# A change to a kernel

A Trainium2 kernel in raw Bass. Each change is traced through the code before it is run; then its result is given, and at the end why.

## The inputs

From the reference program:

~~~python
D_MODEL = 1024
BATCH = 1
SEQ = 256
DEPTH = 2
HEAD_DIM = 64
BLOCK = 128
A_Q_HEADS = 8
A_KV_HEADS = 2
A_GROUP = A_Q_HEADS // A_KV_HEADS
A_WINDOW = 128
B_HEADS = 8
C_HEADS = 16
C_PATTERNS = ((128, 1), (512, 4), (2048, 16))
MEM_LEN = 256
X_HEADS = 4
X_HEAD_DIM = D_MODEL // X_HEADS
D_FF = 2816
RMS_EPS = 1e-6
A_Q_W = A_Q_HEADS * HEAD_DIM
A_KV_W = A_KV_HEADS * HEAD_DIM
B_W = B_HEADS * HEAD_DIM
EVEN_IN = A_Q_W + 2 * A_KV_W + 3 * B_W
EVEN_MIX = A_Q_W + B_W
ODD_IN = 3 * C_HEADS * HEAD_DIM
ODD_MIX = C_HEADS * HEAD_DIM
EPS = 1e-6
A_HEADS = 8
A_DHEAD = 64
A_QK = A_HEADS * 2 * A_DHEAD
A_V = A_HEADS * 2 * A_DHEAD
Q_BLOCK = 128
M_HEADS = 8
M_DQK = 64
M_DV = 128
M_QK = M_HEADS * M_DQK
M_V = M_HEADS * M_DV
CONV_K = 4
CHUNK = 64
F_BIAS_OFFSET = 3.0
FFN_SCALE = 0.5
SPLIT_SIZES = [A_QK, A_QK, A_V, M_QK, M_QK, M_V, M_V, M_HEADS, M_HEADS, 2 * D_MODEL]
SPLIT_IDX = [int(v) for v in np.cumsum(SPLIT_SIZES)[:-1]]
C_IN = int(sum(SPLIT_SIZES))
def setup_inputs(seed=0):
    out = dict(first_inputs(seed))
    for name, value in second_inputs(seed + 1).items():
        if name != "x":
            out[name + "_2"] = value
    return out
def setup_inputs(seed=0):
    import zlib
    import numpy as np
    out = dict(_drawn_inputs(seed))
    spreads = {}
    factors = {'ffn1_norm': 2.839,
     'ev_q_gain': 8.0,
     'ev_k_gain': 8.0,
     'od_q_gain': 8.0,
     'od_k_gain': 8.0,
     'xa_norm': 8.0,
     'xa_mem_norm': 7.409,
     'xa_q_gain': 8.0,
     'xa_k_gain': 8.0,
     'ffn2_norm': 3.619,
     'attn_lam_q1_2': 34.71,
     'conv_b_2': 32.739,
     'igate_b_2': 200.0,
     'gate_b_2': 64.0,
     'ffn2_norm_post_2': 19.989,
     'ev_sinks': 8.0,
     'ffn1_norm_pre_2': 8.0,
     'ffn1_norm_post_2': 8.0,
     'mix_norm_pre_2': 5.994,
     'attn_lam_q2_2': 7.668,
     'attn_lam_k2_2': 8.0,
     'attn_norm_w_2': 8.0,
     'fgate_b_2': 4.374,
     'mlstm_norm_w_2': 8.0,
     'mix_norm_post_2': 8.0,
     'ffn2_norm_pre_2': 5.098}
    for name, (base, spread) in spreads.items():
        noise = np.random.default_rng([zlib.crc32(name.encode()), seed]).standard_normal(out[name].shape)
        drawn = base * np.exp(spread * noise) if base else spread * noise
        out[name] = __import__('jax').numpy.asarray(drawn.astype(out[name].dtype))
    for name, factor in factors.items():
        out[name] = (out[name] * factor).astype(out[name].dtype)
    return out
~~~

## The kernel

This version passes the check below. Parts that the changes do not touch are left out, as marked.

~~~python
import math
from contextlib import ExitStack
import numpy as np
import concourse.bass as bass
from concourse import mybir
F32 = mybir.dt.float32
F32R = mybir.dt.float32r
ALU = mybir.AluOpType
ACT = mybir.ActivationFunctionType
AX = mybir.AxisListType
P = 128
D = 1024
T = 256
C = D // P
DFF = 2816
FJ = DFF // P
HD = 64
EPS = 1e-6
FAR = -1e30
RAW = 4
RING = 6
# ... lines 22 to 83 left out
class Tally:
    def __init__(self):
        self.count = {}
    def next(self, sem, k=1):
        self.count[sem] = self.count.get(sem, 0) + k
        return self.count[sem]
    def so_far(self, sem):
        return self.count.get(sem, 0)
def build(nc, stream_d, x_d, mem_d, vec_d, con_d, biasa_d, biasc_d, heads_d, out_d, stages=STAGES):
    total = sum(TILES[s] for s, _ in stages)
    with ExitStack() as ctx:
        def sb(name, shape, dt=F32):
            return ctx.enter_context(nc.sbuf_tensor(name, shape, dt))
        def sem(name):
            return ctx.enter_context(nc.semaphore(name))
# ... lines 99 to 113 left out
        sq = score[:, :, :, :].rearrange("p a b (c t) -> p (a b c) t", t=T)
        pt = sb("pt", [P, 2, 2 * T])
        rt = sb("rt", [P, 2, 2 * T])
        rstd = {"x": sb("rstd_x", [P, T]), "m": sb("rstd_m", [P, T])}
# ... lines 118 to 121 left out
        w_hi = sb("w_hi", [P, RING, D], F32R)
        w_lo = sb("w_lo", [P, RING, D], F32R)
# ... lines 124 to 138 left out
        n_consts = 8
        x_updates = C * len(stages)
        bank = [ctx.enter_context(nc.psum_tensor(f"bank{i}", [P, 512], F32)) for i in range(8)]
# ... lines 142 to 147 stand in the diff
        halves = con[:, CON["halves"]:CON["halves"] + 32]
        pairs_of, whole_of = (con[:, CON[name]:CON[name] + P] for name in ("pairs", "whole"))
        ident = con[:, CON["ident"]:CON["ident"] + P]
        after = con[:, CON["after"]:CON["after"] + P]
# ... lines 152 to 154 left out
        def gain(name, c=0):
            return vec[:, VEC[name] + c:VEC[name] + c + 1]
        def acc(c):
            return bank[c // 2][:, (c % 2) * T:(c % 2 + 1) * T]
        raw_loaded = [sem(f"raw_loaded{i}") for i in range(RAW)]
        hi_split, lo_split, tile_mm, acc_done = sem("hi_split"), sem("lo_split"), sem("tile_mm"), sem("acc_done")
        gate_read, up_read, first_scaled = sem("gate_read"), sem("up_read"), sem("first_scaled")
        silu_done, hmul_done, hhi_done, hlo_done = sem("silu_done"), sem("hmul_done"), sem("hhi_done"), sem("hlo_done")
        x_ready, sq_made, sq_first, sq_second = sem("x_ready"), sem("sq_made"), sem("sq_first"), sem("sq_second")
        ss_ready, root_ready, rstd_ready = sem("ss_ready"), sem("root_ready"), sem("rstd_ready")
        norm_hi, norm_lo, mem_hi, mem_lo = sem("norm_hi"), sem("norm_lo"), sem("mem_hi"), sem("mem_lo")
        rcol_mm, rcol_ready = sem("rcol_mm"), sem("rcol_ready")
        w_evac, v_ready = sem("w_evac"), sem("v_ready")
        hsq, hss, hroot, hrecip, h_bc, qk_ready = (sem("hsq"), sem("hss"), sem("hroot"), sem("hrecip"), sem("h_bc"),
                                                   sem("qk_ready"))
        s_mm, max_done, exp_done, recip_done = sem("s_mm"), sem("max_done"), sem("exp_done"), sem("recip_done")
        p_ready, a_part, a_ready = sem("p_ready"), sem("a_part"), sem("a_ready")
        tr_done, pt_ready = sem("tr_done"), sem("pt_ready")
        o_done, o_hi, o_lo, o_out = sem("o_done"), sem("o_hi"), sem("o_lo"), sem("o_out")
        zb_mm, zb_ready, tb_ready, sp_ready = sem("zb_mm"), sem("zb_ready"), sem("tb_ready"), sem("sp_ready")
        af_mm, e_ready, ex_ready, ab_ready = sem("af_mm"), sem("e_ready"), sem("ex_ready"), sem("ab_ready")
        g_x, g_sp, g_rows, gcol_mm, gcol_ready = (sem("g_x"), sem("g_sp"), sem("g_rows"), sem("gcol_mm"),
                                                  sem("gcol_ready"))
        conv_ready, silu_qk = sem("conv_ready"), sem("silu_qk")
        mb_mm, st_mm, d_ready, wt_ready, eb_ready = (sem("mb_mm"), sem("st_mm"), sem("d_ready"), sem("wt_ready"),
                                                     sem("eb_ready"))
# ... lines 181 to 187 stand in the diff
        act_step, dve_step, pool_step, out_done = sem("act_step"), sem("dve_step"), sem("pool_step"), sem("out_done")
        def groups_of(kind):
            if kind == "even":
# ... lines 191 to 205 left out
        def bias_of(kind, i):
            if kind == "mix":
# ... lines 208 to 318 left out
        def _(sp):
# ... lines 320 to 335 left out
            for c in range(C):
                sp.wait_ge(x_ready, x_updates - C + c + 1)
# ... lines 338 to 340 left out
        def _(pe):
# ... lines 342 to 348 left out
            v_out = [None]
            tail_out = {}
            stat_read = [0]
# ... lines 352 to 357 stand in the diff
                pe.wait_ge(hi_split, n + 1)
                pe.wait_ge(lo_split, n + 1)
            def w_tile(n, slot, out, hi, lo, ready=None):
                wait_split(n)
                for c in range(C):
                    if ready:
                        ready(c)
                    wh, wl = w_hi[:, slot, c * P:(c + 1) * P], w_lo[:, slot, c * P:(c + 1) * P]
                    mm(out, wh, hi[:, c, :], c == 0, False)
                    mm(out, wh, lo[:, c, :], False, False)
                    last = mm(out, wl, hi[:, c, :], False, c == C - 1)
                return last.then_inc(tile_mm, 1)
# ... lines 370 to 376 left out
            def three(buf, tiles, where):
                k, n = turn[0] % 2, at[0]
                outs = [bank[i] for i in where or (W_BANKS[k], W_BANKS[1 - k], T_BANK)]
                hi, lo = act_of[buf]
                ready = fresh.pop(buf)
# ... lines 382 to 398 left out
            def w_next(buf, read_by, where=None):
# ... lines 400 to 404 left out
                w_tile(at[0], at[0] % RING, out[:, 0:T], *act_of[buf], fresh.pop(buf, None))
                at[0] += 1
            def v_half(buf, half):
# ... lines 408 to 410 left out
                hi, lo = act_of[buf]
                assert buf not in fresh
                wait_split(at[0])
                slot = at[0] % RING
                for e in range(4):
                    c = 4 * half + e
                    wh, wl = w_hi[:, slot, e * T:(e + 1) * T], w_lo[:, slot, e * T:(e + 1) * T]
                    for b in range(2):
                        o, tok = out[:, b * T:(b + 1) * T], slice(b * P, b * P + P)
                        mm(o, hi[:, c, tok], wh, c == 0 and b == 0, False, True)
                        mm(o, lo[:, c, tok], wh, False, False, True)
                        last = mm(o, hi[:, c, tok], wl, False, c == C - 1, True)
                last.then_inc(tile_mm, 1)
                at[0] += 1
# ... lines 425 to 430 stand in the diff
                mm(bank[stat][:, 0:T], ones, sq[:, 0, :], True, False)
                pe.wait_ge(sq_second, t.next(sq_second))
# ... lines 433 to 438 stand in the diff
                pe.wait_ge(sq_made, t.next(sq_made))
                last = mm(bank[STAT][:, 0:T], ones, sq[:, c, :], c == 0, c == C - 1)
                if c == C - 1:
                    last.then_inc(ss_ready, 1)
            def each(s):
                base = t.so_far(s)
                t.next(s, C)
# ... lines 446 to 451 stand in the diff
                base = k * FJ
                n0 = at[0]
                ready = each(norm_lo)
                def first_three():
                    outs = [*gate_up_of(0, after_mixer), gate_up_of(1, after_mixer)[0]]
                    for i in range(3):
                        wait_split(n0 + i)
                    for c in range(C):
                        ready(c)
                        for i in range(3):
                            slot = (n0 + i) % RING
                            wh, wl = w_hi[:, slot, c * P:(c + 1) * P], w_lo[:, slot, c * P:(c + 1) * P]
                            mm(outs[i], wh, hi[:, c, :], c == 0, False, True)
                            mm(outs[i], wh, lo[:, c, :], False, False, True)
                            last = mm(outs[i], wl, hi[:, c, :], False, c == C - 1, True)
                            if c == C - 1:
                                last.then_inc(tile_mm, 1)
                def gate_up(n, slot, j, J):
                    for part, freed in ((0, gate_read), (1, up_read)):
                        pe.wait_ge(freed, J - 1)
                        w_tile(n + part, (slot + part) % RING, gate_up_of(j, False)[part], hi, lo)
                def down(n, slot, jj, J, first=False, final=False):
                    wait_split(n)
                    pe.wait_ge(hlo_done, J + 1)
                    for c in range(C):
                        out = acc(c)
# ... lines 478 to 482 left out
                            last.then_inc(acc_done, 1)
                    last.then_inc(tile_mm, 1)
# ... lines 485 to 492 stand in the diff
                gate_up(n0 + 7, (s0 + 1) % RING, 3, base + 3)
                down(n0 + 9, (s0 + 3) % RING, 1, base + 1)
                with pe.Fori(0, (FJ - 4) // 2) as i:
                    for u in range(2):
                        n, slot, J = i * 6 + (n0 + 10 + 3 * u), (s0 + 10 + 3 * u) % RING, i * 2 + (base + 4 + u)
                        gate_up(n, slot, 4 + u, J)
                        down(n + 2, (slot + 2) % RING, u, J - 2)
                for j in (FJ - 2, FJ - 1):
# ... lines 501 to 509 stand in the diff
                    w_next(u[0], w_evac, *u[3:])
# ... lines 511 to 517 stand in the diff
                    for half in range(2):
                        v_half(u[0], half)
                    v_of[u[3]] = t.so_far(v_ready)
# ... lines 521 to 523 left out
                elif kind == "stat":
                    pe.wait_ge(hroot, t.so_far(hroot))
                    sum_squares()
                elif kind == "col":
                    pe.wait_ge(rstd_ready, t.so_far(rstd_ready))
                    for b in range(2):
                        last = mm(bank[COL_BANK][:, b:b + 1], rstd[u[0]][0:1, b * P:(b + 1) * P], ones[0:1, 0:1], True, True)
# ... lines 531 to 538 left out
            def head_sums(name, i, layer, a, b):
# ... lines 540 to 542 left out
                if pair == 0:
                    pe.wait_ge(root_ready, t.so_far(root_ready))
# ... lines 545 to 590 left out
            def attention(kind, layer):
# ... lines 592 to 653 left out
                def outputs(tile, c0, c1):
                    hi, lo = act_of["a" if kind == "xa" else "b"]
# ... lines 656 to 782 left out
            def mixer(kind, layer):
# ... lines 784 to 805 left out
                if kind != "mix":
# ... lines 807 to 809 left out
                    for _ in range(C - 3):
                        w_next("b", x_ready)
# ... lines 812 to 815 left out
                fresh["b"] = pairs(first_part)
# ... lines 817 to 822 left out
                fresh["b"] = lambda c: pe.wait_ge(sp_lo, merged + c + 1)
                for k in range(C):
                    w_next("b", y_ready)
# ... lines 826 to 828 left out
                t.next(x_ready, C)
            previous = "ffn"
            for stage, index in stages:
                if stage == "ffn":
                    ffn(index, previous != "ffn")
# ... lines 834 to 844 stand in the diff
            spread_of = []
            att = [None]
            qk_of = {}
# ... lines 848 to 850 left out
            def chain(ins):
                ins.then_inc(act_step, 1)
                act.wait_ge(act_step, t.next(act_step))
            def split(m, raw_slot, slot, count_raw, used=True):
                act.wait_ge(raw_loaded[raw_slot], count_raw)
                if used:
                    act.wait_ge(tile_mm, m - (RING - 1))
                nc.scalar.copy(w_hi[:, slot, :], raw[:, raw_slot, :]).then_inc(hi_split, 1)
            def split_to(m):
                while done[0] < min(m, total):
                    n = done[0]
                    split(n, n % RAW, n % RING, 16 * (n // RAW + 1), n >= RING)
                    done[0] += 1
            def next_tile():
                split_to(at[0] + AHEAD + 1)
                at[0] += 1
            def root(out, factor, e, stat=STAT):
# ... lines 868 to 873 stand in the diff
                if t.so_far(act_step):
                    act.wait_ge(act_step, t.so_far(act_step))
                nc.scalar.activation(warmed[:, :], one[:, :], f).then_inc(act_step, 1)
# ... lines 877 to 882 stand in the diff
                    high(high_of["a"], x[:, c, :], name, c, norm_hi)
                    square(c, x[:, c, :])
            def ffn(k, following, after_mixer):
                base, n0 = k * FJ, at[0]
# ... lines 887 to 892 left out
                def step(u, n, J, splits):
# ... lines 894 to 897 left out
                    if splits:
                        splits(2)
# ... lines 900 to 906 stand in the diff
                split_to(n0 + 7)
                h_high(0, base)
                split_to(n0 + 8)
                silu(1, first_scaled, 3 * k + 3)
                h_high(1, base + 1)
                first = n0 + 4 + AHEAD
                rounds = (FJ - 2) // 4
                if n0 + FFN_TILES == total:
                    rounds -= 1
                with act.Fori(0, rounds) as i:
                    for u in range(4):
                        def splits(e, u=u):
                            m = first + 3 * u + e
                            split(i * 12 + m, m % RAW, m % RING, i * (16 * (12 // RAW)) + 16 * (m // RAW + 1))
                        step(u % 2, i * 12 + (n0 + 4 + 3 * u), i * 4 + (base + 2 + u), splits)
                done[0] = first + 12 * rounds
                for j in range(2 + 4 * rounds, FJ):
                    split_to(n0 + 3 * j + 1 + AHEAD)
                    step(j % 2, n0 + 3 * j - 2, base + j, None)
# ... lines 926 to 928 left out
                if following or k >= 4:
                    warm(ACT.Sqrt)
                if k >= 4:
                    for g in range(C // 2):
                        if g < 3:
                            act.wait_ge(acc_done, t.so_far(acc_done) - 2 + g)
                        else:
# ... lines 936 to 942 stand in the diff
                if kind == "w":
                    next_tile()
                    evac_of[u[2]] = t.next(w_evac)
                    turn[0] += len(u) == 3
# ... lines 947 to 953 stand in the diff
                    turn[0] += 0 if u[3] else 2
                elif kind in ("v", "vh"):
# ... lines 956 to 964 left out
                    for b in range(2):
                        nc.scalar.activation(dst[:, b, T * i:T * i + T], out[:, b * T:(b + 1) * T], ACT.Copy,
                                             scale=rcol[norm][:, b:b + 1]).then_inc(v_ready, 1)
# ... lines 968 to 972 left out
                elif kind == "stat":
                    root(rstd[u[0]][:, :], 1.0 / D, 0)
# ... lines 975 to 998 left out
            def head_squares(name, i, layer, a, b):
# ... lines 1000 to 1010 left out
                if a == b:
                    chain(nc.scalar.activation(s[:, 0, :], z[:, a, :], ACT.Square))
                    nc.scalar.activation(s[:, 1, :], z[:, a, :], ACT.Square).then_inc(hsq, 1)
                else:
                    nc.scalar.activation(s, z[:, a:a + 2, :], ACT.Square).then_inc(hsq, 1)
            def head_root(name, i, layer, a, b):
                _, wide, _, factor, e = head_norm_of(name, i, layer)
# ... lines 1018 to 1031 left out
                nc.scalar.activation(rt[0:rows, n % 2, 0:T], bank[STAT][0:rows, 0:T], ACT.Sqrt, bias=eps[0:rows, e:e + 1],
                                     scale=factor).then_inc(hroot, 1)
            def attention(kind, layer):
# ... lines 1035 to 1041 left out
                def exps(g):
                    if g >= 2:
                        act.wait_ge(recip_done, base[recip_done] + g - 1)
                    for m, (_, _, _, head) in enumerate(groups[g]["maps"]):
                        k = 2 * (g % 2) + m
                        act.wait_ge(max_done, base[max_done] + nm * g + m + 1)
                        if kind == "even":
                            nc.scalar.activation(es[:, k, :], nmx[:, k, :], ACT.Exp,
                                                 bias=gain("sinks", head)).then_inc(act_step, 1)
                            t.next(act_step)
                        for b, (lo, hi) in enumerate(spans(kind)):
                            p = score[:, g % 2, m, lo:hi]
                            source, sign = (bank[2 * (g % 2)][:, lo:hi], 1.0) if kind == "xa" else (p, -1.0)
# ... lines 1055 to 1118 left out
            def lstm(layer):
# ... lines 1120 to 1124 left out
                for h in range(8):
# ... lines 1126 to 1131 left out
                    nc.scalar.activation(w, w, ACT.Exp, scale=-1.0).then_inc(wt_ready, 1)
# ... lines 1133 to 1141 left out
            def merge_gates(layer, c0, c1):
                for c in range(c0, c1):
                    nc.scalar.activation(z[:, 32 + c, :], z[:, 32 + c, :], ACT.Sigmoid,
                                         bias=gain(f"gateb{layer}", c)).then_inc(gate_ready, 1)
            def mixer(kind, layer, following):
# ... lines 1147 to 1194 left out
                for k in range(C):
                    next_tile()
                    out = bank[W_BANKS[(turn[0] + k) % 2]][:, 0:T]
# ... lines 1198 to 1204 stand in the diff
            act.wait_ge(dve_step, n_consts)
            act.wait_ge(gain_loaded, 16)
            for c in range(C):
# ... lines 1208 to 1214 left out
            previous = "ffn"
            for (stage, index), following in zip(stages, gains_after(stages)):
                if stage == "ffn":
                    ffn(index, following, previous != "ffn")
# ... lines 1219 to 1229 stand in the diff
            att = [None]
            def chain(ins):
                ins.then_inc(dve_step, 1)
                dve.wait_ge(dve_step, t.next(dve_step))
            def minus(out, a, hi):
                return nc.vector.tensor_tensor(out, a, hi.bitcast(F32), ALU.subtract)
# ... lines 1236 to 1238 left out
            def split_to(m):
                while done[0] < min(m, total):
                    split(done[0], done[0] % RAW, done[0] % RING)
# ... lines 1242 to 1245 left out
            def factors(r, own=None):
                dve.wait_ge(root_ready, t.next(root_ready))
                if own:
                    nc.vector.reciprocal(r, r).then_inc(rstd_ready, 1)
                    dve.wait_ge(rstd_ready, t.next(rstd_ready))
                else:
                    chain(nc.vector.reciprocal(r, r))
            def low(hi, lo, source, name, c, made, signal):
                dve.wait_ge(made, t.next(made))
                nc.vector.scalar_tensor_tensor(lo[:, c, :], source, gain(name, c), hi[:, c, :].bitcast(F32),
                                               ALU.mult, ALU.subtract).then_inc(signal, 1)
            def add_squares():
                base = t.so_far(sq_made)
                t.next(sq_made, C)
                for c in range(C // 2 + 1, C):
                    dve.wait_ge(sq_made, base + c + 1)
                    ins = nc.vector.tensor_tensor(sq[:, C // 2, :], sq[:, C // 2, :], sq[:, c, :], ALU.add)
# ... lines 1263 to 1277 stand in the diff
                def add(c):
                    dve.wait_ge(dve_step, base + c + 1)
                    nc.vector.tensor_tensor(x[:, c, :], temp[:, c, :], x[:, c, :], ALU.add).then_inc(x_ready, 1)
# ... lines 1281 to 1293 stand in the diff
                def gate_scale(j, n):
                    dve.wait_ge(tile_mm, n + 1)
                    nc.vector.tensor_tensor(sil[:, j % 2, :], gate_up_of(j, after_mixer)[0], r, ALU.mult)\
                        .then_inc(gate_read, 1)
                def up_scale(j, n):
                    dve.wait_ge(tile_mm, n + 1)
                    nc.vector.tensor_tensor(hmid[:, j % 2, :], gate_up_of(j, after_mixer)[1], r, ALU.mult)\
                        .then_inc(up_read, 1)
                def raw_copy(out, source, n, signal):
                    dve.wait_ge(tile_mm, n + 1)
                    nc.vector.tensor_copy(out, source).then_inc(signal, 1)
                def rescale(part, signal, count):
                    dve.wait_ge(signal, count)
                    nc.vector.tensor_tensor(part, part, r, ALU.mult).then_inc(first_scaled, 1)
                def product(jj, J, ready=up_read, count=None):
                    dve.wait_ge(ready, count or J + 1)
                    dve.wait_ge(silu_done, J + 1)
                    nc.vector.tensor_tensor(hmid[:, jj, :], sil[:, jj, :], hmid[:, jj, :], ALU.mult)\
# ... lines 1312 to 1326 left out
                split_to(n0 + 5)
                raw_copy(sil[:, 0, :], gate_up_of(0, after_mixer)[0], n0, gate_read)
                raw_copy(hmid[:, 0, :], gate_up_of(0, after_mixer)[1], n0 + 1, up_read)
                raw_copy(sil[:, 1, :], gate_up_of(1, after_mixer)[0], n0 + 2, gate_read)
# ... lines 1331 to 1333 left out
                split_to(n0 + 6)
                product(0, base, first_scaled, 3 * k + 2)
                rescale(sil[:, 1, :], gate_read, base + 2)
                up_scale(1, n0 + 3)
                h_low(0, base)
                split_to(n0 + 7)
# ... lines 1340 to 1345 stand in the diff
                    rounds -= 1
                with dve.Fori(0, rounds) as i:
                    for u in range(4):
                        def splits(e, u=u):
                            m = first + 3 * u + e
                            split(i * 12 + m, m % RAW, m % RING)
                        step(u % 2, i * 12 + (n0 + 4 + 3 * u), i * 4 + (base + 2 + u), splits)
                done[0] = first + 12 * rounds
                for j in range(2 + 4 * rounds, FJ):
                    split_to(n0 + 3 * j + 1 + AHEAD)
# ... lines 1356 to 1362 stand in the diff
                        if c < 6:
                            dve.wait_ge(acc_done, t.so_far(acc_done) + c // 2 + 1)
                        else:
                            dve.wait_ge(tile_mm, at[0])
                        residual(c, acc(c), 0.5)
                        x_low(following, c - 1)
                    x_low(following, C - 1)
                t.next(acc_done, 3)
                t.next(x_ready, C)
            def unit(kind, *u):
                if kind == "w":
# ... lines 1374 to 1376 left out
                    nc.vector.tensor_tensor(z[:, tile, :], out[:, 0:T], rstd[norm][:, :], ALU.mult).then_inc(w_evac, 1)
# ... lines 1378 to 1380 left out
                elif kind == "trio":
                    _, norm, tiles, where = u
# ... lines 1383 to 1388 stand in the diff
                        if i == 2:
                            next_tile()
                        nc.vector.tensor_tensor(z[:, tile, :], outs[i][:, 0:T], rstd[norm][:, :], ALU.mult).then_inc(w_evac, 1)
# ... lines 1392 to 1404 left out
                elif kind == "stat":
                    factors(rstd[u[0]][:, :], True)
# ... lines 1407 to 1425 left out
            def head_reciprocal(name, i, layer, a, b):
# ... lines 1427 to 1431 left out
                nc.vector.reciprocal(r, r).then_inc(hrecip, 1)
# ... lines 1433 to 1437 left out
                nc.vector.scalar_tensor_tensor(z[:, a, :], z[:, a, :], gains[0], r, ALU.mult, ALU.mult).then_inc(dve_step, 1)
                t.next(dve_step)
                nc.vector.scalar_tensor_tensor(z[:, b, :], z[:, b, :], gains[1], r, ALU.mult, ALU.mult).then_inc(qk_ready, 1)
                t.next(qk_ready)
            def head_scale(name, layer, group):
# ... lines 1443 to 1447 left out
                for p, (i, a, b) in enumerate(group):
                    gains = head_norm_of(name, i, layer)[2]
                    for e, tile in enumerate((a,) if a == b else (a, b)):
                        r = outs[2 * p + e][:, 0:T] if len(outs) == 4 else outs[e][:, p * T:(p + 1) * T]
                        last = nc.vector.scalar_tensor_tensor(z[:, tile, :], z[:, tile, :], gains[e], r, ALU.mult, ALU.mult)
                        if e == 0 and a != b:
                            last.then_inc(dve_step, 1)
# ... lines 1455 to 1457 left out
            def attention(kind, layer):
# ... lines 1459 to 1464 left out
                def biased(g):
                    for m, (_, _, _, head) in enumerate(groups[g]["maps"]):
# ... lines 1467 to 1469 left out
                        if kind == "xa":
                            chain(nc.vector.tensor_reduce(mx[:, k, :], src.rearrange("p (b n) -> p b n", b=2), AX.X, ALU.max))
                            nc.vector.tensor_scalar(nmx[:, k, :], mx[:, k, :], -1.0, None, ALU.mult).then_inc(max_done, 1)
# ... lines 1473 to 1475 left out
                        for b, (lo, hi) in enumerate(spans(kind)):
# ... lines 1477 to 1480 left out
                            if b == 0:
                                last.then_inc(dve_step, 1)
                                t.next(dve_step)
                        last.then_inc(max_done, 1)
                def reciprocals(g):
                    k = 2 * (g % 2)
                    dve.wait_ge(exp_done, base[exp_done] + nm * (g + 1))
                    sums, out = rs[:, k:k + nm, :], rr[:, k:k + nm, :]
# ... lines 1489 to 1495 left out
                def combine(g):
                    dve.wait_ge(a_part, base[a_part] + g + 1)
                    dve.wait_ge(recip_done, base[recip_done] + g + 1)
                    for b, (lo, hi) in enumerate(spans(kind)):
                        p0, p1 = (score[:, g % 2, m, lo:hi] for m in range(2))
                        last = nc.vector.scalar_tensor_tensor(p0, p0, rr[:, 2 * (g % 2), b:b + 1], p1, ALU.mult, ALU.add)
                        if b == 0:
                            last.then_inc(dve_step, 1)
# ... lines 1504 to 1534 left out
            def stick():
# ... lines 1536 to 1544 left out
                for g in range(4):
# ... lines 1546 to 1549 left out
                    nc.vector.tensor_tensor(cb[:, pair, :], tb[:, pair, :], two, ALU.mult).then_inc(sp_ready, 1)
# ... lines 1551 to 1555 left out
                for g in range(4):
                    dve.wait_ge(ex_ready, t.next(ex_ready))
                    pair = slice(2 * g, 2 * g + 2)
                    nc.vector.tensor_tensor(zb[:, pair, :], zb[:, pair, :], two, ALU.mult).then_inc(ab_ready, 1)
# ... lines 1560 to 1562 left out
            def gates(layer, step):
                xf, e, g, m = hmid[0:8, 0, :], hmid[0:8, 1, :], sil[0:8, 0, :], sil[0:8, 1, :]
                if step == 0:
                    dve.wait_ge(w_evac, t.so_far(w_evac))
                    chain(nc.vector.tensor_copy(xf, z[32:40, 48, :]))
                    nc.vector.tensor_scalar(xf, xf, vec[0:8, VEC[f"fb{layer}"]:VEC[f"fb{layer}"] + 1], -1.0,
                                            ALU.add, ALU.mult).then_inc(g_x, 1)
# ... lines 1570 to 1593 left out
            def lstm(layer):
# ... lines 1595 to 1597 left out
                def distance(h):
# ... lines 1599 to 1602 left out
                    nc.vector.scalar_tensor_tensor(w[:, 0:T], rows[:, 0:T], gcol[:, h:h + 1], future[:, 0:T],
                                                   ALU.subtract, ALU.add).then_inc(dve_step, 1)
                    t.next(dve_step)
                    nc.vector.scalar_tensor_tensor(w[:, T:T + P], rows[:, P:T], gcol[:, 8 + h:9 + h], future[:, T:T + P],
                                                   ALU.subtract, ALU.add).then_inc(d_ready, 1)
                def result(h):
# ... lines 1609 to 1613 left out
                    nc.vector.tensor_copy(z[:, 8 + h, :], nd[:, 0:T]).then_inc(dve_step, 1)
                    t.next(dve_step)
                    nc.vector.scalar_tensor_tensor(den2[:, h, :], e, EPS, e, ALU.mult, ALU.mult).then_inc(hm_ready, 1)
# ... lines 1617 to 1631 left out
            def mixer(kind, layer, following):
# ... lines 1633 to 1662 left out
                for k in range(C):
# ... lines 1664 to 1667 left out
                    nc.vector.tensor_tensor(z[:, 16 + k, :], bank[W_BANKS[turn[0] % 2]][:, 0:T], z[:, 32 + k, :],
                                            ALU.mult).then_inc(mrg_ready, 1)
# ... lines 1670 to 1675 left out
                for k in range(C):
# ... lines 1677 to 1679 left out
                    chain(nc.vector.tensor_tensor(z[:, 40 + k, :], bank[W_BANKS[turn[0] % 2]][:, 0:T], z[:, 40 + k, :],
                                                  ALU.mult))
                    turn[0] += 1
                    dve.wait_ge(mrg_ready, first + C)
                    nc.vector.tensor_tensor(z[:, 16 + k, :], z[:, 16 + k, :], z[:, 40 + k, :], ALU.add)\
                        .then_inc(mrg_ready, 1)
                    if k:
                        part(k - 1)
                part(C - 1)
# ... lines 1689 to 1694 stand in the diff
            for k, value in enumerate((EPS, HD * EPS, T * EPS, EPS / diff_scale(0) ** 2, EPS / diff_scale(1) ** 2,
                                       4 * EPS, 1e-30)):
                nc.vector.memset(eps[:, k:k + 1], value).then_inc(dve_step, 1)
            nc.vector.memset(one[:, :], 1.0).then_inc(dve_step, 1)
            t.next(dve_step, n_consts)
            split_to(3)
            dve.wait_ge(gain_loaded, 16)
            for c in range(C):
                dve.wait_ge(x_loaded[2 * c // C], 16)
                x_low("ffn0", c)
            dve.wait_ge(par_loaded, 16)
            nc.vector.tensor_scalar(nsink[:, :], vec[:, VEC["sinks"]:VEC["sinks"] + 8], -1.0, None, ALU.mult).then_inc(dve_step, 1)
            t.next(dve_step)
            split_to(AHEAD)
            previous = "ffn"
            for (stage, index), following in zip(stages, gains_after(stages)):
                if stage == "ffn":
                    ffn(index, following, previous != "ffn")
# ... lines 1713 to 1718 stand in the diff
            high_of, low_of = {"a": a_hi, "b": b_hi}, {"a": a_lo, "b": b_lo}
            pool.dma_start(vec[:, 0:C], vec_d[:, 0:C]).then_inc(gain_loaded, 16)
            evac_of = {}
            def chain(ins):
                ins.then_inc(pool_step, 1)
                pool.wait_ge(pool_step, t.next(pool_step))
            def add_squares():
                base = t.so_far(sq_made)
                t.next(sq_made, C)
                for c in range(1, C // 2):
                    pool.wait_ge(sq_made, base + c + 1)
                    ins = nc.gpsimd.tensor_tensor(sq[:, 0, :], sq[:, 0, :], sq[:, c, :], ALU.add)
                    if c < C // 2 - 1:
                        chain(ins)
                ins.then_inc(sq_first, 1)
            def unit(kind, *u):
# ... lines 1735 to 1739 left out
                elif kind == "mem":
                    add_squares()
# ... lines 1742 to 1746 left out
                elif kind == "gated":
# ... lines 1748 to 1752 left out
                    nc.gpsimd.tensor_tensor(out, out, z[:, 24 + 2 * i:26 + 2 * i, :], ALU.mult).then_inc(ym_ready, 1)
            def conv(layer, c):
# ... lines 1755 to 1758 left out
                for back in range(4):
                    if back == 0:
                        ins = nc.gpsimd.tensor_scalar(out, src, tap(3), gain(f"convb{layer}", c), ALU.mult, ALU.add)
                    else:
                        chain(nc.gpsimd.tensor_scalar(term[:, back:T], src[:, 0:T - back], tap(3 - back), 1.0,
                                                      ALU.mult, ALU.mult))
                        ins = nc.gpsimd.tensor_tensor(out[:, back:T], out[:, back:T], term[:, back:T], ALU.add)
                    if back < 3:
                        chain(ins)
                ins.then_inc(conv_ready, 1)
# ... lines 1769 to 1801 left out
            n0 = 0
# ... lines 1803 to 1807 left out
            add_squares()
            for (stage, index), following in zip(stages, gains_after(stages)):
                if stage == "ffn" and index == 0:
                    spread(n0, 2, mem, mem_d, C // 2, mem_loaded)
                    spread(n0 + 16, 3, bias_tiles("even"), biasa_d.rearrange("p (a t) -> p a t", t=T), 4, bias_loaded)
                if stage == "ffn" and index == 1:
                    pool.wait_ge(x_ready, t.so_far(x_ready))
                    spread(n0, 6, bias_tiles("odd"), biasc_d.rearrange("p (a t) -> p a t", t=T), 4, bias_loaded)
                n0 += TILES[stage]
                if stage != "ffn":
                    for u in before(stage, index):
                        unit(*u)
                    attention(stage, index)
                if stage == "xa":
                    for parts in (high_of, low_of):
                        parts["a"], parts["b"] = parts["b"], parts["a"]
                if stage == "mix":
                    for h in range(8):
                        for u in lstm_between(h, index):
                            unit(*u)
# ... lines 1828 to 1838 stand in the diff
    import concourse.bacc as _bacc
    from concourse import mybir as _mybir
    from concourse.bass_utils import run_bass_kernel_spmd as _run
# ... lines 1842 to 1850 left out
    return _np.ascontiguousarray(_np.asarray(got).transpose(2, 1, 0).reshape(1, T, D))
ARGS = ["stream", "x", "mem", "vec", "con", "biasa", "biasc", "heads"]
def pack(inputs):
    a = {k: np.asarray(v) for k, v in inputs.items()}
    def w_tiles(w):
        n = w.shape[1] // P
        return w.reshape(C, P, n, P).transpose(2, 1, 0, 3).reshape(n, P, D)
    def v_tiles(w):
        n = w.shape[1] // T
        return w.reshape(2, 4, P, n, T).transpose(3, 0, 2, 1, 4).reshape(2 * n, P, D)
# ... lines 1861 to 1863 left out
    def ffn(w_gu, w_down):
# ... lines 1865 to 1875 left out
    for stage, i in STAGES:
# ... lines 1877 to 1943 left out
~~~

## The check

Each version is built for the chip and then run in the instruction-level simulator with its race detector on. The run must end, and the outputs must be finite and agree with the reference within bounds. A version can fail by a data race, a semaphore race, a deadlock, NaN or inf, wrong values, a read of memory that it has not written, or a refusal by the build. The simulator fills memory that was never written with NaN and refuses most reads of bytes that still belong to an earlier tile.

## Change 1, to the kernel above

~~~diff
--- before.py
+++ after.py
@@ -142,6 +142,8 @@
         W_BANKS = (5, 7)
         STAT = 6
         FFN_STAT = 3
+        def has_post(stage, index):
+            return stage == "mix" or stage == "ffn" and index >= 4
         def gate_up_of(j, after_mixer):
             return bank[4 + 2 * (j % 2)][:, 0:T], bank[2 if j == 0 and after_mixer else 5 + 2 * (j % 2)][:, 0:T]
         ones = con[:, CON["ones"]:CON["ones"] + P]
@@ -181,7 +183,7 @@
         pm_ready, nd_mm, hm_ready = sem("pm_ready"), sem("nd_mm"), sem("hm_ready")
         mo_ready, ym_ready, lam_sum, lam_exp = sem("mo_ready"), sem("ym_ready"), sem("lam_sum"), sem("lam_exp")
         sp_hi, sp_lo, gate_ready, mrg_ready = sem("sp_hi"), sem("sp_lo"), sem("gate_ready"), sem("mrg_ready")
-        y_ready = sem("y_ready")
+        y_ready, floor_made = sem("y_ready"), sem("floor_made")
         gain_loaded, par_loaded, con_loaded = sem("gain_loaded"), sem("par_loaded"), sem("con_loaded")
         x_loaded = [sem(f"x_loaded{half}") for half in range(2)]
         mem_loaded, bias_loaded = sem("mem_loaded"), sem("bias_loaded")
@@ -352,6 +354,7 @@
             att = [None]
             act_of = {"a": (a_hi, a_lo), "b": (b_hi, b_lo)}
             fresh = {}
+            rescaled = [False]
             def mm(out, lhsT, rhs, start, stop, shared=False):
                 return nc.tensor.matmul(out, lhsT, rhs, start=start, stop=stop, skip_group_check=shared)
             def wait_split(n):
@@ -425,6 +428,12 @@
             def sum_squares(stat=STAT):
                 if t.next(root_ready) > 1:
                     pe.wait_ge(root_ready, t.so_far(root_ready) - 1)
+                if rescaled[0]:
+                    pe.wait_ge(sq_second, t.next(sq_second))
+                    mm(bank[stat][:, 0:T], ones, sq[:, 0, :], True, True).then_inc(ss_ready, 1)
+                    t.next(rstd_ready)
+                    t.next(sq_made, C)
+                    return
                 if t.so_far(sq_first) == 0:
                     pe.wait_ge(con_loaded, 32)
                 pe.wait_ge(sq_first, t.next(sq_first))
@@ -433,6 +442,16 @@
                 mm(bank[stat][:, 0:T], ones, sq[:, C // 2, :], False, True).then_inc(ss_ready, 1)
                 t.next(rstd_ready)
                 t.next(sq_made, C)
+            def sum_of_parts():
+                base = t.so_far(sq_made)
+                t.next(sq_made, C)
+                pe.wait_ge(root_ready, t.next(root_ready) - 1)
+                pe.wait_ge(sq_second, t.next(sq_second))
+                mm(bank[STAT][:, 0:T], ones, sq[:, 0, :], True, False)
+                for c in (C - 2, C - 1):
+                    pe.wait_ge(sq_made, base + c + 1)
+                    last = mm(bank[STAT][:, 0:T], ones, sq[:, c, :], False, c == C - 1)
+                last.then_inc(ss_ready, 1)
             def sum_chunk(c):
                 if c == 0:
                     pe.wait_ge(root_ready, t.next(root_ready) - 1)
@@ -446,6 +465,8 @@
                 return lambda c: pe.wait_ge(s, base + c + 1)
             def pairs(base):
                 return lambda c: pe.wait_ge(sp_lo, base + c // 2 + 1) if c % 2 == 0 else None
+            def sums_at_half(stat=STAT):
+                return (lambda c: sum_squares(stat) if c == C // 2 else None) if rescaled[0] else None
             def once(s, value):
                 return lambda c: pe.wait_ge(s, value) if c == 0 else None
             def ffn(k, after_mixer):
@@ -485,8 +506,9 @@
                 (hi, lo), h = act_of["a"], act_of["b"]
                 s0 = n0 % RING
                 first_three()
-                sum_squares(FFN_STAT)
-                w_tile(n0 + 3, (s0 + 3) % RING, gate_up_of(1, False)[1], hi, lo)
+                if not rescaled[0]:
+                    sum_squares(FFN_STAT)
+                w_tile(n0 + 3, (s0 + 3) % RING, gate_up_of(1, False)[1], hi, lo, sums_at_half(FFN_STAT))
                 gate_up(n0 + 4, (s0 + 4) % RING, 2, base + 2)
                 pe.wait_ge(root_ready, t.so_far(root_ready))
                 down(n0 + 6, s0, 0, base, first=True)
@@ -501,9 +523,11 @@
                     n = n0 + FFN_TILES - FJ + j
                     down(n, n % RING, j % 2, base + j, final=j == FJ - 1)
                 at[0] += FFN_TILES
-                if k >= 4:
+                if k == 7:
                     for c in range(C):
                         sum_chunk(c)
+                elif k >= 4:
+                    sum_of_parts()
                 t.next(x_ready, C)
             def unit(kind, *u):
                 if kind == "w":
@@ -511,7 +535,10 @@
                     evac_of[u[2]] = t.so_far(w_evac)
                 elif kind == "trio":
                     three(u[0], u[2], u[3])
-                    sum_squares()
+                    if rescaled[0]:
+                        fresh[u[0]] = sums_at_half()
+                    else:
+                        sum_squares()
                 elif kind == "att":
                     next(att[0])
                 elif kind == "v":
@@ -834,11 +861,13 @@
                 else:
                     mixer(stage, index)
                 previous = stage
+                rescaled[0] = has_post(stage, index)
         @blk.scalar
         def _(act):
             t = Tally()
             high_of, low_of = {"a": a_hi, "b": b_hi}, {"a": a_lo, "b": b_lo}
             at = [0]
+            rescaled = [False]
             done = [0]
             turn = [0]
             hs_count, batch_count = [0], [0]
@@ -868,6 +897,7 @@
                 act.wait_ge(ss_ready, t.next(ss_ready))
                 nc.scalar.activation(out, bank[stat][:, 0:T], ACT.Sqrt, bias=eps[:, e:e + 1], scale=factor)\
                     .then_inc(root_ready, 1)
+                t.next(root_ready)
             def high(hi, source, name, c, signal):
                 nc.scalar.activation(hi[:, c, :], source, ACT.Copy, scale=gain(name, c)).then_inc(signal, 1)
             def warm(f):
@@ -877,6 +907,15 @@
                 t.next(act_step)
             def square(c, source):
                 nc.scalar.activation(sq[:, c, :], source, ACT.Square).then_inc(sq_made, 1)
+            def token_scale(factor, e, following):
+                scale = rt[:, 0, 0:T]
+                root(scale, factor, e)
+                if following:
+                    act.wait_ge(root_ready, t.so_far(root_ready))
+                    nc.scalar.activation(rt[:, 1, 0:T], scale, ACT.Square, scale=math.sqrt(EPS * D / P))\
+                        .then_inc(floor_made, 1)
+            def pre_root(out, stat=STAT):
+                root(out, 1.0 / D, 6 if rescaled[0] else 0, stat)
             def x_high(name, c):
                 act.wait_ge(x_ready, t.next(x_ready))
                 if name:
@@ -900,7 +939,7 @@
                     act.wait_ge(tile_mm, n + 3)
                     h_high(u, J)
                 split_to(n0 + 5)
-                root(rstd["x"][:, :], 1.0 / D, 0, FFN_STAT)
+                pre_root(rstd["x"][:, :], FFN_STAT)
                 warm(ACT.Silu)
                 split_to(n0 + 6)
                 silu(0, first_scaled, 3 * k + 1)
@@ -936,7 +975,7 @@
                             act.wait_ge(tile_mm, at[0])
                         for c in (2 * g, 2 * g + 1):
                             square(c, acc(c))
-                    root(rt[:, 0, 0:T], 4.0 / D, 5)
+                    token_scale(4.0 / D, 5, following)
                 for c in range(C):
                     x_high(following, c)
             def unit(kind, *u):
@@ -947,7 +986,7 @@
                 elif kind == "trio":
                     next_tile()
                     next_tile()
-                    root(rstd[u[1]][:, :], 1.0 / D, 0)
+                    pre_root(rstd[u[1]][:, :])
                     next_tile()
                     for tile in u[2]:
                         evac_of[tile] = t.next(w_evac)
@@ -1198,7 +1237,7 @@
                     act.wait_ge(tile_mm, at[0])
                     square(k, out)
                     nc.scalar.copy(z[:, 8 + k, :], out).then_inc(y_ready, 1)
-                root(rt[:, 0, 0:T], 1.0 / D, 0)
+                token_scale(1.0 / D, 0, following)
                 for c in range(C):
                     x_high(following, c)
             split_to(3)
@@ -1219,11 +1258,13 @@
                 else:
                     mixer(stage, index, following)
                 previous = stage
+                rescaled[0] = has_post(stage, index)
         @blk.vector
         def _(dve):
             t = Tally()
             high_of, low_of = {"a": a_hi, "b": b_hi}, {"a": a_lo, "b": b_lo}
             at = [0]
+            rescaled = [False]
             done = [0]
             turn = [0]
             batch_count = [0]
@@ -1263,15 +1304,38 @@
                     if c < C - 1:
                         chain(ins)
                 ins.then_inc(sq_second, 1)
-            def x_low(name, c):
+            def x_low(name, c, sums=add_squares):
                 if name and c >= 0:
                     low(high_of["a"], low_of["a"], x[:, c, :], name, c, norm_hi, norm_lo)
                     if c == C - 1:
-                        add_squares()
+                        sums()
+            def fold_squares():
+                dve.wait_ge(sq_made, t.next(sq_made, C))
+                for n in (4, 2, 1):
+                    chain(nc.vector.tensor_tensor(sq[:, 0:n, :], sq[:, 0:n, :], sq[:, n:2 * n, :], ALU.add))
+                dve.wait_ge(floor_made, t.next(floor_made))
+                nc.vector.tensor_tensor(sq[:, 0, :], sq[:, 0, :], rt[:, 1, 0:T], ALU.add).then_inc(sq_second, 1)
+            def part_of_squares():
+                base = t.so_far(sq_made)
+                for c in range(1, C - 2):
+                    dve.wait_ge(sq_made, base + c + 1)
+                    ins = nc.vector.tensor_tensor(sq[:, 0, :], sq[:, 0, :], sq[:, c, :], ALU.add)
+                    if c < C - 3:
+                        chain(ins)
+                ins.then_inc(sq_second, 1)
+            def inverse_scale():
+                chain(nc.vector.reciprocal(rstd["m"][:, :], rt[:, 0, 0:T]))
+            def restore_x():
+                for c in range(C):
+                    ins = nc.vector.tensor_tensor(x[:, c, :], x[:, c, :], rstd["m"][:, :], ALU.mult)
+                    if c < C - 1:
+                        ins.then_inc(dve_step, 1)
+                        t.next(dve_step)
+                chain(ins)
             def residual(c, source, factor):
                 nc.vector.scalar_tensor_tensor(x[:, c, :], source, factor, x[:, c, :], ALU.mult, ALU.add)\
                     .then_inc(x_ready, 1)
-            def post_norm(source, name, following):
+            def last_norm(source, name):
                 r = rt[:, 0, 0:T]
                 factors(r)
                 temp = z[:, 16:24, :]
@@ -1281,13 +1345,33 @@
                 t.next(sq_made, C)
                 base = t.so_far(dve_step)
                 t.next(dve_step, C)
-                for c in range(C + 2):
+                for c in range(C + 1):
                     if c < C:
                         nc.vector.scalar_tensor_tensor(temp[:, c, :], source(c), gain(name, c), r, ALU.mult, ALU.mult)\
                             .then_inc(dve_step, 1)
-                    if 1 <= c <= C:
+                    if c:
                         add(c - 1)
-                    x_low(following, c - 2)
+            def post_norm(source, name, following):
+                t.next(sq_made, C)
+                dve.wait_ge(root_ready, t.next(root_ready))
+                temp = z[:, 16:24, :]
+                base = t.so_far(dve_step)
+                t.next(dve_step, C)
+                def scaled(c):
+                    if c < C:
+                        nc.vector.tensor_tensor(temp[:, c, :], x[:, c, :], rt[:, 0, 0:T], ALU.mult).then_inc(dve_step, 1)
+                def add(c):
+                    dve.wait_ge(dve_step, base + c + 1)
+                    nc.vector.scalar_tensor_tensor(x[:, c, :], source(c), gain(name, c), temp[:, c, :], ALU.mult, ALU.add)\
+                        .then_inc(x_ready, 1)
+                scaled(0)
+                add(0)
+                scaled(1)
+                for c in range(C):
+                    scaled(c + 2)
+                    if c + 1 < C:
+                        add(c + 1)
+                    x_low(following, c, fold_squares)
             def ffn(k, following, after_mixer):
                 base, n0 = k * FJ, at[0]
                 r = rstd["x"][:, :]
@@ -1340,6 +1424,9 @@
                 product(1, base + 1)
                 split_to(n0 + 8)
                 h_low(1, base + 1)
+                if rescaled[0]:
+                    inverse_scale()
+                    restore_x()
                 first = n0 + 4 + AHEAD
                 rounds = (FJ - 2) // 4
                 if n0 + FFN_TILES == total:
@@ -1356,7 +1443,10 @@
                     step(j % 2, n0 + 3 * j - 2, base + j, None)
                 at[0] += FFN_TILES
                 split_to(at[0] + AHEAD)
-                if k >= 4:
+                if k == 7:
+                    last_norm(acc, f"post{k}")
+                elif k >= 4:
+                    part_of_squares()
                     post_norm(acc, f"post{k}", following)
                 else:
                     for c in range(C):
@@ -1383,6 +1473,8 @@
                     n, k = at[0], turn[0] % 2
                     outs = [bank[i] for i in where or (W_BANKS[k], W_BANKS[1 - k], T_BANK)]
                     next_tile()
+                    if rescaled[0]:
+                        inverse_scale()
                     factors(rstd[norm][:, :], True)
                     dve.wait_ge(tile_mm, n + 3)
                     for i, tile in enumerate(tiles):
@@ -1689,6 +1781,7 @@
                 for k in range(C):
                     next_tile()
                     turn[0] += 1
+                restore_x()
                 dve.wait_ge(y_ready, t.next(y_ready, C))
                 post_norm(lambda c: z[:, 8 + c, :], f"mixpost{layer}", following)
                 t.next(x_ready, C)
@@ -1713,6 +1806,7 @@
                 else:
                     mixer(stage, index, following)
                 previous = stage
+                rescaled[0] = has_post(stage, index)
         @blk.gpsimd
         def _(pool):
             t = Tally()
@@ -1828,11 +1922,10 @@
                     for k in range(C):
                         for u in projection_between(k, index):
                             unit(*u)
-                post = stage == "mix" or stage == "ffn" and index >= 4
-                if post:
-                    t.next(sq_made, C)
                 t.next(x_ready, C)
-                if following:
+                if has_post(stage, index):
+                    t.next(sq_made, 2 * C if following else C)
+                elif following:
                     add_squares()
 def kernel(**inputs):
     import numpy as _np
~~~

### Trace

1. Hunks in order:
   - `has_post`, semaphore `floor_made`, PE flag `rescaled`.
   - `sum_squares`: one-matmul branch on `sq[:, 0, :]`.
   - `sum_of_parts`: bank 6, `sq` slots 0, 6, 7, `sq_second`, `sq_made`, `root_ready`.
   - `sums_at_half`: sum issued inside a weight tile; PE `ffn` uses it on tile n0+3 (bank 7, sum in bank 3); trio defers it through `fresh`.
   - ACT: `root` counts `root_ready`; `token_scale` writes `rt[:, 0]` and `rt[:, 1]`; `pre_root` uses eps column 6 when rescaled.
   - DVE: `fold_squares`, `part_of_squares`, `inverse_scale` (`rstd["m"]`), `restore_x`, `last_norm`, a new `post_norm`, and calls in ffn, trio and mixer.
   - Pool: no squares after a post stage, 2C counted.

2. Does the algebra hold? The old form was x + y·g/r. The new `post_norm` makes x' = x·r + y·g, with r in `rt[:, 0, 0:T]`. The next norm needs mean(x'²) + EPS·r². ACT writes `rt[:, 1]` = r²·EPS·D/P; the ones matmul sums it over P = 128 partitions to r²·EPS·D, and `1.0 / D` gives EPS·r². Eps column 6 holds 1e-30, the seventh value in the memset loop. For ffn, r = sqrt(4·mean + 4·EPS), so y·g/r includes the half factor as before. `restore_x` multiplies by 1/r. The values match.

3. Square counts. For ffn 5, ACT makes 8 squares of acc and then 8 of x'. DVE `part_of_squares` takes base without advancing; c=1 waits base+2, c=3 waits base+4, c=5 waits base+6 and increments `sq_second`. `post_norm` advances by 8, and `fold_squares` waits for the next 8. PE advances 8 in `sum_of_parts` and 8 in the next rescaled `sum_squares`. Pool advances `2 * C if following else C`. All agree. Slots 0..5 are folded and PE adds 6 and 7, so every slot is counted once. At k = 7, `sum_chunk` and `last_norm` count 8.

4. Does `sq_first` drift? Pool skips its add after a post stage, and the PE branch returns before `t.next(sq_first)`. Both sides omit it. `sq_second` gets one increment from part and one from fold, and PE waits for each. A mixer's post sum uses `sum_chunk`, taking no `sq_second`; DVE's mixer calls no `part_of_squares`. This agrees too.

5. Can ACT overwrite `sq` while PE reads the post sum? `x_high` waits `x_ready`; DVE's `add` comes after `root_ready`, which needs `ss_ready` from PE's last matmul. Ordered.

6. `fold_squares` by hand: n=4 adds slots 4..7 to 0..3, n=2 adds 2..3, n=1 adds slot 1. Each is chained, as the Trainium skill's Vector page requires for a read after a write on that engine. Then `floor_made` is waited for before `rt[:, 1]` is read. ACT waits its own `root_ready` before its Square reads `scale`; `root` now counts each call, and all printed increments of `root_ready` sit in `root`. `floor_made` is made only when `following` holds, as fold is called only then.

7. `post_norm` trips. `scaled(0)`, `add(0)` waiting base+1, `scaled(1)`; then c=0: `scaled(2)`, `add(1)` waiting base+2, low(0). At c=3: `scaled(5)`, `add(4)`, low(3). At c=7: `scaled(9)` does nothing, no add, low(7), fold. Eight `scaled` increments match `t.next(dve_step, C)`. low(c) waits `norm_hi`, which ACT gives after `x_ready`, so x[c] is written before low reads it. `scaled(c)` has finished reading x[c] before `add(c)` writes it.

8. Can `restore_x` overwrite x while ACT still reads it? ACT's last read is `square(c, x[:, c, :])`; fold waited for all eight. Its factor is chained. In ffn it runs before the rounds loop, and nothing printed reads x there until the post norm. In the mixer it precedes `post_norm`.

9. Lifetime of `rt[:, 0]`. The reader after `post_norm` is `inverse_scale`, early in ffn or before `factors` in trio. In the mixer, `head_root` also writes `rt`, but it follows projections which DVE evacuates after `inverse_scale`. In ffn, the next `root` waits for `ss_ready`, downstream of DVE's `part_of_squares`. No overwrite shows. `rstd["m"]` belongs to the memory norm; the post stages (mix, ffn index ≥ 4) take norm "x" in the printed ffn code. Whether the mixer body uses "m" lies in omitted lines.

10. Banks in ffn 6: `first_three` writes 4, 5, 6; tile n0+3 writes 7 with the sum in bank 3 at c=4. Bank 3 holds acc(6) and acc(7), which DVE reads in `add`. PE waits `sq_second` from fold, which follows all adds. A `first_mm` clears bits only in its own bank, per the Trainium skill's PSUM page, so splitting bank 7's accumulation around it is harmless. `down(..., first=True)` waits for `root_ready` counted after the sum. DVE must split tile n0+3 first: `split_to(n0 + 5)` precedes its factors, so that wait closes.

11. The trio: `fresh[u[0]]` is popped by the next `w_next`, so the sum is issued at c=4 of that tile. Could that tile wait for an evacuation of the trio, which itself waits for the sum? `w_next` waits in omitted lines, and its bank comes from an optional `where`; the trio's banks may also be given, in which case `turn` does not advance. The unit list that decides this is left out. If the tile lands on a trio bank and waits for its evacuation, PE would hang; the printed lines do not establish that. `v_half` asserts that its buffer is not in `fresh`, so a "v" unit on the trio's buffer next would stop the build, also undecided. Splits for the fourth tile: DVE's one `next_tile` before `factors` reaches n+AHEAD, consistent with a lookahead of about four tiles.

12. New operands are legal: DVE reads one PSUM source with SBUF `temp` and an SBUF gain; fold stays in SBUF; no Pool operand touches PSUM. `last_norm` keeps the old final arithmetic with `range(C + 1)`, ending in `add(7)`.

13. Forecast: the counters, arithmetic and buffer lifetimes close. The riskiest new access is PE's write of bank 3 in mid-tile, closed by `pe.wait_ge(sq_second, t.next(sq_second))`. The remaining doubt is a hang at the deferred trio sum, whose deciding lines are omitted. A pass is expected.

Verdict before the run: it passes the check (chance of passing: 75 in 100).

### Result

The version passed the check.

## Why change 1 passed

A near version failed with a data race:

~~~text
RaceCondition: Single-core race (core 0)
READ(rt) without proper synchronization with prior op WRITE(rt) which is Activation instruction #1103, but this READ is only synchronized with Activation instructions through #1102.
Prior Instruction I-15737 : ACT Activation wait:S[ss_ready]>=11 out=[dt.float32@rt_set:[[1024, 128], [1, 256]]] in=[dt.float32@bank6_set:[[512, 128], [1, 256]], dt.float32@eps_set+5:[[7, 128], [1, 1]], 0.00390625, 0] func=ActivationFunctionType.Sqrt  update:S[root_ready]++1
[cut]
~~~

From that version to this one:

~~~diff
--- before.py
+++ after.py
@@ -898,4 +898,5 @@
                 nc.scalar.activation(out, bank[stat][:, 0:T], ACT.Sqrt, bias=eps[:, e:e + 1], scale=factor)\
                     .then_inc(root_ready, 1)
+                t.next(root_ready)
             def high(hi, source, name, c, signal):
                 nc.scalar.activation(hi[:, c, :], source, ACT.Copy, scale=gain(name, c)).then_inc(signal, 1)
~~~

The easiest place to break is `token_scale` on ACT. `root(scale, factor, e)` writes `rt[:, 0, 0:T]` with a Sqrt, and the following Square reads the same bytes. Between them stands `act.wait_ge(root_ready, t.so_far(root_ready))`. It works only because `root` now ends with `t.next(root_ready)`, which makes the value waited for include this Sqrt's increment.

The near version lacks only that line. No other printed ACT line counts `root_ready`, so the wait asked for 0 and was always met. The message fits: the write is a Sqrt with scale 0.00390625 = 4/1024 and `eps_set+5`, which is the call `token_scale(4.0 / D, 5, following)`; it carries `S[root_ready]++1`. The READ is synchronized only through Activation #1102, one short of #1103. The reader's own line is cut, so the Square is likely, not named.

The deciding rule is that, off TensorE, queue order does not make an earlier result visible to the next operation on the same engine. The message shows the checker enforcing it. The Trainium skill's VectorE page reports stale same-engine reads without a semaphore, including a ScalarE accumulator output used as the next `scale` operand. This Sqrt and Square pair on a chip is not run.

The trace in hindsight. The forecast was right. Step 6 decided it: the Square waits on `root_ready`, and `root` counts each call. Step 9 is false in "downstream of DVE's `part_of_squares`": at k = 7 PE runs `sum_chunk` and DVE runs `last_norm`, so no `part_of_squares` runs there.

Step 4's "A mixer's post sum uses `sum_chunk`" and step 11's "about four tiles" rest on left-out lines. Step 10's banks 4, 5, 6 assume ffn 6 follows another ffn; after a mixer the second would be bank 2, and the stage order is left out. Step 13 ranked the bank 3 write above the `rt` read that failed in the near version. The pass settles step 11's two open doubts for this build: the deferred sum did not hang, and the assertion did not stop it.

To carry over. When an added instruction reads what the preceding instruction on the same engine wrote, and waits on a running count, check that this engine's own tally is advanced for that write; otherwise the wait can be for a value already met.
